# Expert phase: waits around the Vector engine's row-dot reductions and their two scratch PSUM tensors

A Trainium2 kernel in raw Bass, reviewed for correctness before it was run.

## The reference

~~~python
import jax, jax.numpy as jnp
from jax import lax
import numpy as np
D_MODEL = 1024
BATCH = 1
SEQ = 1024
DEPTH = 1
CHUNK = 64
Q_BLOCK = 128
EPS = 1e-6
GLA_HEADS = 4
GLA_DK = 64
GLA_DV = 128
GLA_RANK = 16
GLA_TAU = 16.0
SB_HEADS = 8
SB_DH = 64
MEM_LEN = 256
MEM_HEADS = 4
MEM_DH = D_MODEL // MEM_HEADS
PEER_HEADS = 8
PEER_NKEYS = 128
PEER_N = PEER_NKEYS * PEER_NKEYS
PEER_DQ = 256
PEER_TOPK = 16
PEER_TOK_BLOCK = 128
GLA_QK = GLA_HEADS * GLA_DK
GLA_V = GLA_HEADS * GLA_DV
SB_W = SB_HEADS * SB_DH
MIX_W = GLA_V + SB_W
_SPLIT_SIZES = (GLA_QK, GLA_QK, GLA_V, GLA_V, GLA_RANK, SB_W, SB_W, SB_W)
IN_COLS = sum(_SPLIT_SIZES)
kernel_name = "hybrid_gla_stickbreak_peer_block"
def _rmsnorm(x, g):
    xf = x.astype(jnp.float32)
    y = xf * lax.rsqrt(jnp.mean(xf * xf, axis=-1, keepdims=True) + EPS)
    return (y * g.astype(jnp.float32)).astype(x.dtype)
def _gla(q, k, v, g):
    B_, S_, H, dk = q.shape
    dv = v.shape[-1]
    n = S_ // CHUNK
    def to_chunks(t):
        return t.reshape(B_, n, CHUNK, H, t.shape[-1]).transpose(1, 0, 3, 2, 4)
    qc, kc, vc, gc = (to_chunks(t) for t in (q * (dk ** -0.5), k, v, g))
    causal = jnp.tril(jnp.ones((CHUNK, CHUNK), dtype=bool))
    def step(state, inp):
        q_, k_, v_, g_ = inp
        b = jnp.cumsum(g_.astype(jnp.float32), axis=-2)
        b_last = b[..., -1:, :]
        o_inter = jnp.einsum('bhcd,bhde->bhce', q_ * jnp.exp(b), state)
        diff = b[:, :, :, None, :] - b[:, :, None, :, :]
        decay = jnp.where(causal[:, :, None], jnp.exp(jnp.minimum(diff, 0.0)), 0.0)
        attn = jnp.einsum('bhtd,bhsd,bhtsd->bhts', q_, k_, decay)
        o = o_inter + jnp.einsum('bhts,bhse->bhte', attn, v_)
        new_state = state * jnp.exp(b_last).swapaxes(-1, -2) + jnp.einsum(
            'bhsd,bhse->bhde', k_ * jnp.exp(b_last - b), v_)
        return new_state, o
    state0 = jnp.zeros((B_, H, dk, dv), jnp.float32)
    _, o = lax.scan(step, state0, (qc, kc, vc, gc))
    return o.transpose(1, 0, 3, 2, 4).reshape(B_, S_, H, dv)
def _stick_breaking(q, k, v):
    B_, S_, H, d = q.shape
    qh = q.transpose(0, 2, 1, 3).astype(jnp.float32) * (d ** -0.5)
    kh = k.transpose(0, 2, 1, 3).astype(jnp.float32)
    vh = v.transpose(0, 2, 1, 3).astype(jnp.float32)
    outs = []
    for i in range(S_ // Q_BLOCK):
        start, end = i * Q_BLOCK, (i + 1) * Q_BLOCK
        z = jnp.einsum('bhtd,bhsd->bhts', qh[:, :, start:end], kh[:, :, :end])
        mask = jnp.arange(end)[None, :] < jnp.arange(start, end)[:, None]
        log_1m = jnp.where(mask, jax.nn.log_sigmoid(-z), 0.0)
        suffix = lax.cumsum(log_1m, axis=3, reverse=True) - log_1m
        a = jnp.where(mask, jnp.exp(jax.nn.log_sigmoid(z) + suffix), 0.0)
        outs.append(jnp.einsum('bhts,bhsd->bhtd', a, vh[:, :, :end]))
    o = jnp.concatenate(outs, axis=2)
    return o.transpose(0, 2, 1, 3)
def _mem_xattn(hn, memn, w_q, w_kv, w_o):
    B_, S_, D = hn.shape
    M = memn.shape[1]
    q = (hn @ w_q).reshape(B_, S_, MEM_HEADS, MEM_DH)
    k, v = jnp.split(memn @ w_kv, 2, axis=-1)
    k = k.reshape(B_, M, MEM_HEADS, MEM_DH)
    v = v.reshape(B_, M, MEM_HEADS, MEM_DH)
    s = jnp.einsum('bshd,bmhd->bhsm', q, k).astype(jnp.float32) * (MEM_DH ** -0.5)
    p = jax.nn.softmax(s, axis=-1).astype(v.dtype)
    o = jnp.einsum('bhsm,bmhd->bshd', p, v).reshape(B_, S_, D)
    return o @ w_o
def _peer(xn, w_pq, sub_keys, u, v_emb):
    B_, S_, D = xn.shape
    T = B_ * S_
    H, K = PEER_HEADS, PEER_TOPK
    xt = xn.reshape(T, D)
    q = (xt @ w_pq).reshape(T, H, 2, PEER_DQ // 2)
    s = jnp.einsum('thpd,hpnd->thpn', q, sub_keys).astype(jnp.float32)
    top_s, top_i = lax.top_k(s, K)
    cand_s = top_s[:, :, 0, :, None] + top_s[:, :, 1, None, :]
    cand_i = top_i[:, :, 0, :, None] * PEER_NKEYS + top_i[:, :, 1, None, :]
    best_s, best_j = lax.top_k(cand_s.reshape(T, H, K * K), K)
    expert = jnp.take_along_axis(cand_i.reshape(T, H, K * K), best_j, axis=-1)
    gate = jax.nn.softmax(best_s, axis=-1)
    nb = T // PEER_TOK_BLOCK
    def block(args):
        xb, eb, gb = args
        ub = u[eb]
        act = jax.nn.gelu(jnp.einsum('thkd,td->thk', ub, xb).astype(jnp.float32),
                          approximate=False)
        w = (gb * act).astype(xb.dtype)
        return jnp.einsum('thk,thkd->td', w, v_emb[eb])
    out = lax.map(block, (xt.reshape(nb, PEER_TOK_BLOCK, D),
                          expert.reshape(nb, PEER_TOK_BLOCK, H, K),
                          gate.reshape(nb, PEER_TOK_BLOCK, H, K)))
    return out.reshape(B_, S_, D)
def setup_inputs(seed: int = 0) -> dict:
    key = jax.random.key(seed)
    ks = jax.random.split(key, 24)
    nrm = jax.random.normal
    f32 = jnp.float32
    L, D = DEPTH, D_MODEL
    def gain(k, shape):
        return 1.0 + 0.02 * nrm(k, shape, f32)
    return {
        "x": nrm(ks[0], (BATCH, SEQ, D), f32),
        "mem": nrm(ks[1], (BATCH, MEM_LEN, D), f32),
        "g_mix": gain(ks[2], (L, D)),
        "w_in": nrm(ks[3], (L, D, IN_COLS), f32) * D ** -0.5,
        "w_alpha_up": nrm(ks[4], (L, GLA_RANK, GLA_QK), f32) * GLA_RANK ** -0.5,
        "b_alpha": 0.1 * nrm(ks[5], (L, GLA_QK), f32),
        "g_gla_out": gain(ks[6], (L, GLA_DV)),
        "w_out": nrm(ks[7], (L, MIX_W, D), f32) * MIX_W ** -0.5,
        "g_mem_q": gain(ks[8], (L, D)),
        "g_mem_kv": gain(ks[9], (L, D)),
        "w_mq": nrm(ks[10], (L, D, D), f32) * D ** -0.5,
        "w_mkv": nrm(ks[11], (L, D, 2 * D), f32) * D ** -0.5,
        "w_mo": nrm(ks[12], (L, D, D), f32) * D ** -0.5,
        "g_ffn": gain(ks[13], (L, D)),
        "w_pq": nrm(ks[14], (L, D, PEER_HEADS * PEER_DQ), f32) * D ** -0.5,
        "sub_keys": nrm(ks[15], (L, PEER_HEADS, 2, PEER_NKEYS, PEER_DQ // 2), f32) * (PEER_DQ // 2) ** -0.5,
        "peer_u": nrm(ks[16], (L, PEER_N, D), f32) * D ** -0.5,
        "peer_v": nrm(ks[17], (L, PEER_N, D), f32) * (PEER_HEADS * PEER_TOPK) ** -0.5,
        "g_final": gain(ks[18], (D,)),
    }
def reference(x, mem, g_mix, w_in, w_alpha_up, b_alpha, g_gla_out, w_out,
              g_mem_q, g_mem_kv, w_mq, w_mkv, w_mo, g_ffn, w_pq, sub_keys,
              peer_u, peer_v, g_final):
    B_, S_, D = x.shape
    split_idx = np.cumsum(_SPLIT_SIZES)[:-1].tolist()
    h = x
    for i in range(DEPTH):
        hn = _rmsnorm(h, g_mix[i])
        proj = hn @ w_in[i]
        qg, kg, vg, og, alr, qs, ksb, vs = jnp.split(proj, split_idx, axis=-1)
        log_alpha = jax.nn.log_sigmoid(
            (alr @ w_alpha_up[i] + b_alpha[i]).astype(jnp.float32)) / GLA_TAU
        o_gla = _gla(qg.reshape(B_, S_, GLA_HEADS, GLA_DK),
                     kg.reshape(B_, S_, GLA_HEADS, GLA_DK),
                     vg.reshape(B_, S_, GLA_HEADS, GLA_DV),
                     log_alpha.reshape(B_, S_, GLA_HEADS, GLA_DK))
        o_gla = _rmsnorm(o_gla, g_gla_out[i]).reshape(B_, S_, GLA_V)
        o_gla = o_gla * jax.nn.silu(og.astype(jnp.float32))
        o_sb = _stick_breaking(qs.reshape(B_, S_, SB_HEADS, SB_DH),
                               ksb.reshape(B_, S_, SB_HEADS, SB_DH),
                               vs.reshape(B_, S_, SB_HEADS, SB_DH)).reshape(B_, S_, SB_W)
        mix = jnp.concatenate([o_gla, o_sb], axis=-1).astype(h.dtype)
        h = h + mix @ w_out[i]
        h = h + _mem_xattn(_rmsnorm(h, g_mem_q[i]), _rmsnorm(mem, g_mem_kv[i]),
                           w_mq[i], w_mkv[i], w_mo[i])
        h = h + _peer(_rmsnorm(h, g_ffn[i]), w_pq[i], sub_keys[i], peer_u[i], peer_v[i])
    return _rmsnorm(h, g_final)
_drawn_inputs = setup_inputs
def setup_inputs(seed=0):
    import zlib
    import numpy as np
    out = dict(_drawn_inputs(seed))
    spreads = {}
    factors = {'g_mix': 2.894,
     'b_alpha': 3.241,
     'g_gla_out': 6.735,
     'g_mem_q': 8.0,
     'g_mem_kv': 8.0,
     'g_ffn': 64.0,
     'g_final': 8.446}
    for name, (base, spread) in spreads.items():
        noise = np.random.default_rng([zlib.crc32(name.encode()), seed]).standard_normal(out[name].shape)
        drawn = base * np.exp(spread * noise) if base else spread * noise
        out[name] = __import__('jax').numpy.asarray(drawn.astype(out[name].dtype))
    for name, factor in factors.items():
        out[name] = (out[name] * factor).astype(out[name].dtype)
    return out
~~~

## The kernel before

This version failed with a data race:

~~~text
RaceCondition: Single-core race (core 0)
WRITE(expert_junk1) without proper synchronization with prior op WRITE(expert_junk1) which is DVE instruction #957, but this WRITE is only synchronized with DVE instructions through #956.
Prior Instruction I-9943 : DVE TENSOR_TENSOR_REDUCE wait:S[expert_landed1]>=16 out=[dt.float32@expert_junk1_set:[[1024, 128], [1, 1024]], dt.float32@expert_dot_set+1:[[32, 128], [1, 1]]] in=[dt.float32@expert_rows_set+2048:[[16384, 128], [1, 1024]], dt.float32@expert_xn_set:[[1024, 128], [1, 1024]], 0, 1] isa_opcode=174 verify=True op_name=TENSOR_TENSOR_REDUCE rd1_en=True subdim=0 shape=CustomDveShape.TTSS imm2=0.0 row=1 perf_max=0 stateful=False 
Current Instruction I-9953 : DVE TENSOR_TENSOR_REDUCE wait:S[expert_landed3]>=16 out=[dt.float32@expert_junk1_set:[[1024, 128], [1, 1024]], dt.float32@expert_dot_set+3:[[32, 128], [1, 1]]] in=[dt.float32@expert_rows_set+6144:[[16384, 128], [1, 1024]], dt.float32@expert_xn_set:[[1024, 128], [1, 1024]], 0, 1] isa_opcode=174 verify=True op_name=TENSOR_TENSOR_REDUCE rd1_en=True subdim=0 shape=CustomDveShape.TTSS imm2=0.0 row=1 perf_max=0 stateful=False 
~~~

Parts that the change does not touch are left out, as marked.

~~~python
from contextlib import ExitStack
import concourse.bass as bass
from concourse import mybir
F32 = mybir.dt.float32
F32R = mybir.dt.float32r
U32 = mybir.dt.uint32
ALU = mybir.AluOpType
ACT = mybir.ActivationFunctionType
AX = mybir.AxisListType.X
ds = bass.ds
P = 128
SEQ = 1024
D = 1024
KT = D // P
NB = SEQ // P
HALF = 512
EPS = 1e-6
GLA_HEADS, GLA_DK, GLA_DV, RANK, TAU = 4, 64, 128, 16, 16.0
CHUNK = 64
SUB = 16
NSUB = CHUNK // SUB
SB_HEADS, SB_DH = 8, 64
MEM, MEM_HEADS, MEM_DH = 256, 4, 256
MB = MEM // P
PH, NKEYS, TOPK = 8, 128, 16
EXP_CAP = 80.0
LN_EXP = "natural_log_exp_and_others"
F_QG, F_KG, F_QS, F_KS, NFEAT = 0, 2, 4, 8, 12
T_VG, T_OG, T_VS, NTOK = 0, 1, 2, 3
# ... lines 30 to 42 left out
class Core:
# ... lines 44 to 47 left out
    def sem(self, name):
        self.phase_sems.append(self.nc.alloc_semaphore(name=name))
        return self.phase_sems[-1]
    def end_phase(self):
        self.stale, self.phase_sems = self.phase_sems, []
        for s in self.stale:
            self.nc.release_semaphore(s)
# ... lines 55 to 61 left out
    def sb(self, name, shape, dt=F32, ctx=None):
        return (ctx or self.ctx).enter_context(self.nc.sbuf_tensor(name, shape, dt))
# ... lines 64 to 91 left out
def norm_phase(co, name, tok, nb, gain, feat, rstd, loads=()):
# ... lines 93 to 100 left out
    S = 2
    hi, lo = feat
    with ExitStack() as cx:
# ... lines 104 to 108 left out
        pt = [cx.enter_context(nc.psum_tensor(f"{name}_pt{j}", [P, KT, P], F32)) for j in range(S)]
        junk = [cx.enter_context(nc.psum_tensor(f"{name}_junk{j}", [P, D], F32)) for j in range(2)]
# ... lines 111 to 176 left out
class Weights:
    def __init__(self, co, name, ctx, n, per, piece, raw_slots=4, U=4):
        self.co, self.n, self.per, self.piece, self.R, self.U = co, n, per, piece, raw_slots, U
        sem = lambda what: co.nc.alloc_semaphore(name=f"{name}_{what}")
# ... lines 181 to 222 left out
def feature_gemm_phase(co, name, act_t, width, w, out):
# ... lines 224 to 230 left out
    with ExitStack() as cx:
        banks = [cx.enter_context(nc.psum_tensor(f"{name}_bank{j}", [P, HALF], F32)) for j in range(U * parts)]
# ... lines 233 to 268 left out
def token_gemm_phase(co, name, act_t, nb, w, evac, loads=(), beside=None):
# ... lines 270 to 272 left out
    U = w.U
# ... lines 274 to 276 left out
    KP = KT * P // HALF
    with ExitStack() as cx:
        banks = [cx.enter_context(nc.psum_tensor(f"{name}_bank{j}", [P, HALF], F32)) for j in range(nb)]
# ... lines 280 to 284 left out
        def _(sp):
            def more():
                for dst, src in loads:
                    sp.dma_start(dst, src).then_inc(extra, 16)
            w.loads(sp, more)
            co.fetch_upcoming(sp)
        @block.tensor
# ... lines 292 to 330 left out
def decay_phase(co, act_t, w_alr, w_up, b_alpha, decay):
# ... lines 332 to 337 left out
    with ExitStack() as cx:
# ... lines 339 to 347 left out
        pr = cx.enter_context(nc.psum_tensor("decay_pr", [P, SEQ], F32))
        pg = cx.enter_context(nc.psum_tensor("decay_pg", [P, 2, SEQ], F32))
# ... lines 350 to 407 left out
def gla_phase(co, feat, tok, decay, act_t, w, out):
# ... lines 409 to 416 left out
    NC = P // CHUNK
    HALVES = SEQ // HALF
    with ExitStack() as cx:
# ... lines 420 to 433 left out
        ps = lambda n, shape: cx.enter_context(nc.psum_tensor(n, shape, F32))
# ... lines 435 to 610 left out
def gla_norm_phase(co, heads, tok, ms, gain, mix_t):
# ... lines 612 to 617 left out
    R = NB * GLA_HEADS
    with ExitStack() as cx:
        small = co.sb("glanorm_small", [P, 4, R], ctx=cx)
        g = co.sb("glanorm_gain", [P, 1], ctx=cx)
        pt = [cx.enter_context(nc.psum_tensor(f"glanorm_pt{j}", [P, GLA_HEADS, P], F32)) for j in range(2)]
# ... lines 623 to 677 left out
def stick_phase(co, feat, tok, spare, mix_t, negtri, negone):
# ... lines 679 to 685 left out
    NH = SEQ // HALF
    QB = HALF // P
    S = 4
# ... lines 689 to 691 left out
    N = len(work)
# ... lines 693 to 697 left out
    C = 2
    def upto(flags, n):
        return sum(flags[:n + 1]) if n >= -1 else -sum(flags[n + 1:])
    with ExitStack() as cx:
# ... lines 702 to 710 left out
        pz = [cx.enter_context(nc.psum_tensor(f"stick_pz{j}", [P, HALF], F32)) for j in range(S)]
        po = [[cx.enter_context(nc.psum_tensor(f"stick_po{h}{j}", [P, HALF], F32)) for j in range(NH)] for h in range(2)]
# ... lines 713 to 863 left out
def memory_attention_phase(co, q_t, k_t, v, out_t):
# ... lines 865 to 870 left out
    HD = MEM_DH // P
    with ExitStack() as cx:
# ... lines 873 to 876 left out
        ps = [cx.enter_context(nc.psum_tensor(f"mem_ps{j}", [P, MEM_HEADS, MEM], F32)) for j in range(2)]
        pt = cx.enter_context(nc.psum_tensor("mem_pt", [P, MEM_HEADS * MB, P], F32))
        po = cx.enter_context(nc.psum_tensor("mem_po", [P, KT, P], F32))
# ... lines 880 to 890 left out
        def _(act):
# ... lines 892 to 894 left out
            def exps(b, s):
                act.wait_ge(max_ready, b + 1)
                for h in range(MEM_HEADS):
                    nc.scalar.activation(pr[:, s, h, :], ps[s][:, h, :], ACT.Exp, bias=stat[:, s, 1, h:h + 1],
                                         scale=scale, accum_out=stat[:, s, 2, h:h + 1]).then_inc(probs, 1)
            def body(b, s, more):
                act.wait_ge(turned, b + 1)
                nc.scalar.activation(prt[:, :, :], pt[:, :, :], ACT.Copy).then_inc(turned_sb, 1)
                if more:
                    queries(b + 2, s)
                    exps(b + 2, s)
# ... lines 906 to 911 left out
        def _(pe):
            pe.sem_inc(s_full, 2)
            def attend(b, s):
# ... lines 915 to 919 left out
                last.then_inc(s_full, 1)
            def body(b, s, more):
                pe.wait_ge(normed, b + 1)
                for h in range(MEM_HEADS):
                    for m in range(MB):
                        last = nc.tensor.transpose(pt[:, MB * h + m, :], pr[:, s, h, m * P:(m + 1) * P], co.ident[:, :])
                last.then_inc(turned, 1)
                if more:
                    attend(b + 2, s)
                pe.wait_ge(turned_sb, b + 1)
# ... lines 930 to 944 left out
        def _(dve):
# ... lines 946 to 952 left out
            def norms(b, s):
# ... lines 954 to 956 left out
                nc.vector.tensor_tensor(pr[:, s, :, :], pr[:, s, :, :],
                                        inv.unsqueeze(2).broadcast_to([P, MEM_HEADS, MEM]), ALU.mult).then_inc(normed, 1)
            def body(b, s, more):
                link.restart()
                if more:
                    maxima(b + 2, s)
                dve.wait_ge(o_full, b + 1)
                hi, lo = (o[:, :, ds(b * P, P)] for o in out_t)
                link(nc.vector.tensor_copy(hi, po[:, :, :]))
                low(nc, lo, po[:, :, :], hi).then_inc(o_taken, 1)
                if more:
                    norms(b + 2, s)
            for b in range(2):
# ... lines 970 to 973 left out
def key_scores_phase(co, act_t, w, sub_keys, scores):
    nc = co.nc
    sem = lambda n: co.sem(f"keys_{n}")
    NT = 2 * PH
    w.begin()
    U = w.U
    q_full = w.used
    keys_landed, q_sb, s_full, s_taken = (sem(n) for n in ("keys_landed", "q_sb", "s_full", "s_taken"))
    S = 2
    xh, xl = act_t
    with ExitStack() as cx:
        sk = co.sb("keys_sk", [P, NT, P], ctx=cx)
        qt = co.sb("keys_qt", [P, S, SEQ], ctx=cx)
        pq = [cx.enter_context(nc.psum_tensor(f"keys_pq{j}", [P, SEQ], F32)) for j in range(S)]
        pss = [cx.enter_context(nc.psum_tensor(f"keys_ps{j}", [P, NB, P], F32)) for j in range(S)]
# ... lines 989 to 1042 left out
def expert_phase(co, scores, rstd, uv, g_ffn, g_final, out):
    nc = co.nc
    sem = lambda n: co.sem(f"expert_{n}")
    G = NB * PH
    ROWS = 8
    DG = 4
    Q = 4
    AHEAD = 2
    E = 2 * D
    landed = [sem(f"landed{j}") for j in range(ROWS)]
    (gains_landed, iota_ready, s_ready, best_ready, exp_ready, index_ready, gate_ready, dots, diag_ready, row_used,
     acc_taken, var_ready, guess_ready, out_ready, stored, done, act_done, end_done) = (
        sem(n) for n in ("gains_landed", "iota_ready", "s_ready", "best_ready", "exp_ready", "index_ready", "gate_ready",
                         "dots", "diag_ready", "row_used", "acc_taken", "var_ready", "guess_ready", "out_ready",
                         "stored", "done", "act_done", "end_done"))
    with ExitStack() as cx:
        sb = lambda n, shape, dt=F32: co.sb(f"expert_{n}", shape, dt, ctx=cx)
        ring = sb("rows", [P, ROWS, E])
        rows = [ring[:, j, :] for j in range(ROWS)]
        gf, gl = sb("gffn", [P, D]), sb("gfinal", [P, D])
        xn, hb, ob = sb("xn", [P, D]), sb("hb", [P, D]), sb("ob", [P, D])
        s_in = sb("s_in", [P, 2, 2, NKEYS])
        s_rest = sb("s_rest", [P, 2, NKEYS])
        top = sb("top", [P, 2, TOPK])
        top_i = sb("top_i", [P, 2, TOPK], U32)
        top_f = sb("top_f", [P, 2, TOPK])
        cand = sb("cand", [P, TOPK, TOPK])
        cand_rest = sb("cand_rest", [P, TOPK, TOPK])
        best = sb("best", [P, Q, TOPK])
        best_j = sb("best_j", [P, TOPK], U32)
        pos = sb("pos", [P, 2, TOPK], U32)
        pos_f = sb("pos_f", [P, 2, TOPK])
        iota = sb("iota", [P, TOPK])
        hot = sb("hot", [P, 2, TOPK, TOPK])
        picked = sb("picked", [P, 2, TOPK])
        index = sb("index", [P, Q, TOPK], U32)
        gate = sb("gate", [P, Q, TOPK])
        small = sb("small", [P, 3, Q])
        small2 = sb("small2", [P, 4])
        dot = sb("dot", [P, 2, TOPK])
        wt = sb("wt", [P, 2, 2, TOPK])
        dg = sb("dg", [P, DG, P])
        acc = cx.enter_context(nc.psum_tensor("expert_acc", [P, D], F32))
        junk = [cx.enter_context(nc.psum_tensor(f"expert_junk{j}", [P, D], F32)) for j in range(2)]
        block = cx.enter_context(nc.Block())
        groups = scores.rearrange("p b (h c) n -> p (b h) (c n)", c=2)
        def over_blocks(eng, body):
            body(0, False, False)
            with eng.Fori(1, NB - 1) as b:
                body(b, True, False)
            body(NB - 1, True, True)
        @block.sync
        def _(sp):
            sp.dma_start(gf[:, :], g_ffn.broadcast_to([P, D])).then_inc(gains_landed, 16)
            sp.dma_start(gl[:, :], g_final.broadcast_to([P, D])).then_inc(gains_landed, 16)
            sp.sem_inc(stored, 16)
            with sp.Fori(0, NB) as b:
                wait_alone(co, sp, out_ready, b + 1)
                sp.dma_start(out[ds(b, 1)].rearrange("o p d -> p (o d)"), ob[:, :]).then_inc(stored, 16)
                wait_alone(co, sp, stored, 16 * b + 32)
        @block.gpsimd
        def _(pool):
            co.clear_stale(pool)
            pool.iota(iota[:, :], pattern=[[1, TOPK]], base=0, channel_multiplier=0,
                      allow_small_or_imprecise_dtypes=True).then_inc(iota_ready, 1)
            def group(g, q):
                wait_alone(co, pool, index_ready, g + 1)
                for r in range(TOPK):
                    wait_alone(co, pool, row_used, TOPK * g + r + 1)
                    pool.indirect_dma_start(
                        out=rows[r % ROWS], out_offset=None, in_=uv,
                        in_offset=bass.IndirectOffsetOnAxis(ap=index[:, q, r:r + 1], axis=0),
                        bounds_check=NKEYS * NKEYS - 1, oob_is_err=False).then_inc(landed[r % ROWS], 16)
            def body(b, more, last):
                for h in range(PH):
                    group(PH * b + h, h % Q)
            over_blocks(pool, body)
        @block.vector
        def _(dve):
            LOWEST = -3.0e38
            count = [0]
            def put(ins):
                count[0] += 1
                ins.then_inc(done, 1)
                return count[0]
            def have(n):
                dve.wait_ge(done, n)
            def restart():
                have(count[0])
                dve.sem_clear(done)
                count[0] = 0
            flat = lambda x: x[:, :, :].rearrange("p a b -> p (a b)")
            def select(g, q, i2):
                S = [s_in[:, i2, c, :] for c in range(2)]
                R = [s_rest[:, c, :] for c in range(2)]
                lo, hi = slice(0, 8), slice(8, 16)
                wait_alone(co, dve, s_ready, g + 1)
                m = [put(nc.vector.max(top[:, c, lo], S[c])) for c in range(2)]
                yield
                for c in range(2):
                    have(m[c])
                    put(nc.vector.max_index(top_i[:, c, lo], top[:, c, lo], S[c]))
                yield
                r = [put(nc.vector.match_replace(R[c], top[:, c, lo], S[c], LOWEST)) for c in range(2)]
                yield
                for c in range(2):
                    have(r[c])
                    m[c] = put(nc.vector.max(top[:, c, hi], R[c]))
                yield
                for c in range(2):
                    have(m[c])
                    i = put(nc.vector.max_index(top_i[:, c, hi], top[:, c, hi], R[c]))
                yield
                n = put(nc.vector.tensor_tensor(cand[:, :, :], top[:, 0, :].unsqueeze(2).broadcast_to([P, TOPK, TOPK]),
                                                top[:, 1, :].unsqueeze(1).broadcast_to([P, TOPK, TOPK]), ALU.add))
                have(i)
                put(nc.vector.tensor_copy(top_f[:, :, :], top_i[:, :, :]))
                yield
                have(n)
                n = put(nc.vector.max(best[:, q, lo], flat(cand)))
                yield
                have(n)
                put(nc.vector.max_index(best_j[:, lo], best[:, q, lo], flat(cand)))
                n = put(nc.vector.match_replace(flat(cand_rest), best[:, q, lo], flat(cand), LOWEST))
                yield
                have(n)
                n = put(nc.vector.max(best[:, q, hi], flat(cand_rest)))
                put(nc.vector.tensor_scalar(small[:, 0, q:q + 1], best[:, q, 0:1], -1.0, None, ALU.mult))
                yield
                have(n)
                n = put(nc.vector.max_index(best_j[:, hi], best[:, q, hi], flat(cand_rest)))
                yield
                have(n)
                dve.sem_inc(best_ready, 1)
                put(nc.vector.tensor_scalar(pos[:, 0, :], best_j[:, :], 4, None, ALU.logical_shift_right))
                n = put(nc.vector.tensor_scalar(pos[:, 1, :], best_j[:, :], TOPK - 1, None, ALU.bitwise_and))
                yield
                have(n)
                n = put(nc.vector.tensor_copy(pos_f[:, :, :], pos[:, :, :]))
                yield
                have(n)
                for c in range(2):
                    n = put(nc.vector.tensor_tensor(hot[:, c, :, :],
                                                    pos_f[:, c, :].unsqueeze(2).broadcast_to([P, TOPK, TOPK]),
                                                    iota[:, :].unsqueeze(1).broadcast_to([P, TOPK, TOPK]), ALU.is_equal))
                yield
                for c in range(2):
                    have(n - 1 + c)
                    m[c] = put(nc.vector.tensor_tensor(hot[:, c, :, :], hot[:, c, :, :],
                                                       top_f[:, c, :].unsqueeze(1).broadcast_to([P, TOPK, TOPK]), ALU.mult))
                yield
                have(m[1])
                n = put(nc.vector.tensor_reduce(picked[:, :, :], hot[:, :, :, :], AX, ALU.add))
                have(n)
                n = put(nc.vector.scalar_tensor_tensor(index[:, q, :], picked[:, 0, :], float(NKEYS), picked[:, 1, :],
                                                       ALU.mult, ALU.add))
                yield
                have(n)
                dve.sem_inc(index_ready, 1)
                wait_alone(co, dve, exp_ready, g + 1)
                n = put(nc.vector.reciprocal(small[:, 2, q:q + 1], small[:, 1, q:q + 1]))
                have(n)
                nc.vector.tensor_scalar(gate[:, q, :], best[:, q, :], small[:, 2, q:q + 1], None, ALU.mult)\
                    .then_inc(gate_ready, 1)
                yield
            def finish(b):
                ms, var, tmp, y = (small2[:, j:j + 1] for j in range(4))
                dve.wait_ge(row_used, TOPK * PH * (b + 1) + ROWS)
                nc.vector.tensor_copy(hb[:, :], acc[:, :]).then_inc(acc_taken, 1)
                yield
                yield
                dve.wait_ge(acc_taken, b + 2)
                n = put(nc.vector.tensor_tensor_reduce(ob[:, :], hb[:, :], hb[:, :], 1.0, 0.0, ALU.mult, ALU.add, ms))
                yield
                have(n)
                nc.vector.tensor_scalar(var, ms, 1.0 / D, EPS, ALU.mult, ALU.add).then_inc(var_ready, 1)
                yield
                yield
                yield
                dve.wait_ge(guess_ready, b + 1)
                for _ in range(2):
                    n = put(nc.vector.tensor_tensor(tmp, y, y, ALU.mult))
                    have(n)
                    n = put(nc.vector.tensor_tensor(tmp, tmp, var, ALU.mult))
                    have(n)
                    yield
                    n = put(nc.vector.tensor_scalar(tmp, tmp, -0.5, 1.5, ALU.mult, ALU.add))
                    have(n)
                    n = put(nc.vector.tensor_tensor(y, y, tmp, ALU.mult))
                    have(n)
                    yield
                nc.vector.scalar_tensor_tensor(ob[:, :], hb[:, :], y, gl[:, :], ALU.mult, ALU.mult).then_inc(out_ready, 1)
                yield
            def body(b, more, last):
                have(count[0])
                if more:
                    dve.wait_ge(dots, TOPK * PH * b)
                else:
                    dve.wait_ge(gains_landed, 32)
                n = put(nc.vector.scalar_tensor_tensor(xn[:, :], co.H[:, ds(b, 1), :].rearrange("p o d -> p (o d)"),
                                                       rstd[:, ds(b, 1)], gf[:, :], ALU.mult, ALU.mult))
                have(n)
                for h in range(PH):
                    g = PH * b + h
                    restart()
                    chosen = None if last and h >= PH - AHEAD else select(g + AHEAD, (h + AHEAD) % Q, h % 2)
                    ended = None
                    for r in range(TOPK):
                        dve.wait_ge(landed[r % ROWS], 16 * (TOPK // ROWS * g + r // ROWS + 1))
                        nc.vector.tensor_tensor_reduce(junk[r % 2][:, :], rows[r % ROWS][:, 0:D], xn[:, :], 1.0, 0.0,
                                                       ALU.mult, ALU.add, dot[:, h % 2, r:r + 1]).then_inc(dots, 1)
                        if chosen:
                            next(chosen)
                        if more and h == 0:
                            if r == 1:
                                dve.wait_ge(stored, 16 * b)
                                ended = finish(b - 1)
                            elif r > 1:
                                next(ended, None)
            dve.wait_ge(iota_ready, 1)
            for g in range(AHEAD):
                for _ in select(g, g, g):
                    pass
                restart()
            over_blocks(dve, body)
            for _ in finish(NB - 1):
                pass
        @block.scalar
        def _(act):
            link = Chain(act, act_done)
            def scores_in(g, s):
                nc.scalar.activation(s_in[:, s, :, :].rearrange("p c n -> p (c n)"),
                                     groups[:, ds(g, 1), :].rearrange("p o n -> p (o n)"), ACT.Copy).then_inc(s_ready, 1)
            def exps(g, q):
                act.wait_ge(best_ready, g + 1)
                nc.scalar.activation(best[:, q, :], best[:, q, :], ACT.Exp, bias=small[:, 0, q:q + 1],
                                     accum_out=small[:, 1, q:q + 1]).then_inc(exp_ready, 1)
            def finish(b):
                act.preload_act_table_set(LN_EXP)
                act.wait_ge(var_ready, b + 1)
                link(nc.scalar.activation(small2[:, 2:3], small2[:, 1:2], ACT.Ln))
                nc.scalar.activation(small2[:, 3:4], small2[:, 2:3], ACT.Exp, scale=-0.5).then_inc(guess_ready, 1)
            def body(b, more, last):
                for h in range(PH):
                    g, q, s = PH * b + h, h % Q, h % 2
                    link.restart()
                    act.wait_ge(gate_ready, g + 1)
                    for r in range(TOPK):
                        if r == 2 and not (last and h >= PH - AHEAD - 1):
                            act.wait_ge(index_ready, g + AHEAD)
                            scores_in(g + AHEAD + 1, (h + AHEAD + 1) % 2)
                        if r == 12 and not (last and h >= PH - AHEAD):
                            exps(g + AHEAD, (h + AHEAD) % Q)
                        if r == 7 and h == 0 and more:
                            finish(b - 1)
                        act.wait_ge(dots, TOPK * g + r + 1)
                        link(nc.scalar.activation(wt[:, s, 0, r:r + 1], dot[:, s, r:r + 1], ACT.Gelu))
                        link(nc.scalar.activation(wt[:, s, 1, r:r + 1], wt[:, s, 0, r:r + 1], ACT.Copy,
                                                  scale=gate[:, q, r:r + 1]))
                        act.wait_ge(row_used, TOPK * g + r + 1 + ROWS - DG)
                        nc.scalar.activation(dg[:, r % DG, :], co.ident[:, :], ACT.Copy,
                                             scale=wt[:, s, 1, r:r + 1]).then_inc(diag_ready, 1)
            scores_in(0, 0)
            scores_in(1, 1)
            exps(0, 0)
            act.wait_ge(index_ready, 1)
            scores_in(2, 0)
            exps(1, 1)
            over_blocks(act, body)
            finish(NB - 1)
        @block.tensor
        def _(pe):
            pe.sem_inc(row_used, ROWS)
            def body(b, more, last):
                if more:
                    pe.wait_ge(acc_taken, b)
                for h in range(2):
                    nc.tensor.matmul(acc[:, h * HALF:(h + 1) * HALF], co.ident[:, :],
                                     co.H[:, ds(b, 1), h * HALF:(h + 1) * HALF].rearrange("p o d -> p (o d)"),
                                     start=True, stop=False, skip_group_check=True)
                for g in range(PH):
                    for r in range(TOPK):
                        pe.wait_ge(diag_ready, TOPK * PH * b + (TOPK * g + r + 1))
                        for h in range(2):
                            last_mm = nc.tensor.matmul(acc[:, h * HALF:(h + 1) * HALF], dg[:, r % DG, :],
                                                       rows[r % ROWS][:, D + h * HALF:D + (h + 1) * HALF],
                                                       start=False, stop=False, skip_group_check=True)
                        last_mm.then_inc(row_used, 1)
            over_blocks(pe, body)
    co.end_phase()
def program(nc, a, out):
    with ExitStack() as ctx:
        co = Core(nc, ctx)
        co.steps = ctx.enter_context(nc.semaphore("steps"))
        co.ident = co.sb("ident", [P, P])
        co.H = co.sb("H", [P, NB, D])
        gains = co.sb("gains", [P, 4, KT])
        rstd = co.sb("rstd", [P, NB])
        def halves(name, width, cx):
            return [co.sb(f"{name}_{part}", [P, KT, width], F32R, ctx=cx) for part in ("hi", "lo")]
        mix = ctx.enter_context(ExitStack())
        negtri, negone = co.sb("negtri", [P, P], ctx=mix), co.sb("negone", [P, P], ctx=mix)
        prep = ctx.enter_context(nc.semaphore("prep"))
        gl = ctx.enter_context(nc.semaphore("gl"))
        with nc.Block() as block:
            @block.gpsimd
            def _(pool):
                pool.memset(co.ident[:, :], 0.0).then_inc(prep, 1)
                pool.memset(negone[:, :], -1.0).then_inc(prep, 1)
                pool.memset(negtri[:, :], -1.0).then_inc(prep, 1)
                pool.wait_ge(prep, 3)
                pool.affine_select(out=negtri[:, :], in_=negtri[:, :], compare_op=ALU.is_ge, fill=0.0,
                                   base=0, pattern=[[-1, P]], channel_multiplier=1).then_inc(prep, 1)
                pool.affine_select(out=co.ident[:, :], in_=co.ident[:, :], compare_op=ALU.not_equal, fill=1.0,
                                   base=0, pattern=[[-1, P]], channel_multiplier=1).then_inc(prep, 1)
            @block.sync
            def _(sp):
                sp.dma_start(gains[:, :, :], a['gains'][:, :, :]).then_inc(gl, 16)
                sp.wait_ge(gl, 16)
        xv = a['x'].rearrange("(b p) d -> p b d", p=P)
        loads = [(co.H[:, 2 * j:2 * j + 2, :], xv[:, 2 * j:2 * j + 2, :]) for j in range(4)]
        def pieces(name, n, per, src, cx, **kw):
            return Weights(co, name, cx, n, per, lambda m: src[ds(m, 1)].rearrange("o p c -> p (o c)"), **kw)
        HS = SEQ // HALF
        with mix:
            x_t = halves("x_t", SEQ, mix)
            with ExitStack() as cx:
                heads = co.sb("heads", [P, 1, NB, HALF], ctx=cx)
                def keep(dst):
                    return lambda c, b, bank: nc.vector.tensor_copy(dst[:, ds(c, 1), b, :].rearrange("p o c -> p (o c)"),
                                                                    bank[:, :])
                with ExitStack() as gl:
                    feat = co.sb("feat", [P, F_QS, SEQ], ctx=gl)
                    with ExitStack() as wx:
                        w_values = pieces("values_w", 4, NB, a['w_tok'][0:4], wx).ahead()
                        norm_phase(co, "mixnorm", co.H, NB, gains[:, 0, :], x_t, rstd[:, :], loads=loads)
                        w_feat = pieces("feat_w", F_QS, HS, a['w_feat'][0:F_QS], wx, raw_slots=2).ahead()
                        token_gemm_phase(co, "glavalues", x_t, NB, w_values, keep(heads))
                        feature_gemm_phase(co, "glafeat", x_t, SEQ, w_feat, feat)
                    decay = co.sb("decay", [P, 2, SEQ], ctx=gl)
                    w_stick = pieces("stick_w", NFEAT - F_QS, HS, a['w_feat'][F_QS:NFEAT], gl, raw_slots=2, U=2).ahead()
                    decay_phase(co, x_t, a['w_alr'], a['w_up'], a['b_alpha'], decay)
                    gla_phase(co, feat, heads, decay, x_t, w_stick, co.H)
                tok = co.sb("tok", [P, NTOK - 1, NB, HALF], ctx=cx)
                with ExitStack() as nrm:
                    sq = co.sb("heads_sq", [P, NB, HALF], ctx=nrm)
                    ms = co.sb("heads_ms", [P, NB * GLA_HEADS], ctx=nrm)
                    def squares(link):
                        o = heads[:, 0, :, :]
                        link(nc.vector.tensor_tensor(sq[:, :, :], o, o, ALU.mult))
                        link(nc.vector.tensor_reduce(ms[:, :], sq[:, :, :].rearrange("p b (h e) -> p (b h) e", e=GLA_DV),
                                                     AX, ALU.add))
                    token_gemm_phase(co, "mixtok", x_t, NB, pieces("tok_w", 4 * (NTOK - 1), NB, a['w_tok'][4:4 * NTOK], nrm),
                                     keep(tok), beside=squares)
                    gla_norm_phase(co, heads, tok, ms[:, :], a['g_gla'], x_t)
                stick_phase(co, co.H, tok, heads[:, 0, :, :], x_t, negtri, negone)
            def add(c, b, bank):
                h = co.H[:, b, ds(c * HALF, HALF)]
                return nc.vector.tensor_tensor(h, h, bank[:, :], ALU.add)
            w_out = pieces("out_w", KT, NB, a['w_out'], mix)
            token_gemm_phase(co, "mixout", x_t, NB, w_out, add, loads=loads)
        with ExitStack() as mem:
            k_t = co.sb("k_t", [P, KT, MEM], ctx=mem)
            v_m = co.sb("v_m", [P, MB, D], ctx=mem)
            with ExitStack() as kv:
                m_tok = co.sb("m_tok", [P, MB, D], ctx=kv)
                m_t = halves("m_t", MEM, kv)
                w_mk = pieces("mk_w", KT, 1, a['w_mk'], kv).ahead()
                norm_phase(co, "memnorm", m_tok, MB, gains[:, 2, :], m_t, rstd[:, 0:MB],
                           loads=[(m_tok[:, :, :], a['mem'].rearrange("(b p) d -> p b d", p=P))])
                w_mv = pieces("mv_w", KT, MB, a['w_mv'], kv).ahead()
                feature_gemm_phase(co, "memk", m_t, MEM, w_mk, k_t)
                token_gemm_phase(co, "memv", m_t, MB, w_mv,
                                 lambda c, b, bank: nc.vector.tensor_copy(v_m[:, b, ds(c * HALF, HALF)], bank[:, :]))
            y_t = halves("y_t", SEQ, mem)
            with ExitStack() as cx:
                q_t = co.sb("q_t", [P, KT, SEQ], ctx=cx)
                with ExitStack() as wx:
                    w_mq = pieces("mq_w", KT, HS, a['w_mq'], wx, raw_slots=2).ahead()
                    norm_phase(co, "qnorm", co.H, NB, gains[:, 1, :], y_t, rstd[:, :])
                    feature_gemm_phase(co, "memq", y_t, SEQ, w_mq, q_t)
                w_mo = pieces("mo_w", KT, NB, a['w_mo'], cx, raw_slots=2).ahead()
                memory_attention_phase(co, q_t, k_t, v_m, y_t)
                token_gemm_phase(co, "memout", y_t, NB, w_mo, add)
        scores = co.sb("scores", [P, NB, 2 * PH, NKEYS])
        with ExitStack() as cx:
            z_t = halves("z_t", SEQ, cx)
            w_pq = pieces("pq_w", 2 * PH, 1, a['w_pq'], cx, raw_slots=2).ahead()
            norm_phase(co, "ffnnorm", co.H, NB, gains[:, 3, :], z_t, rstd[:, :])
            key_scores_phase(co, z_t, w_pq, a['sub_keys'], scores)
        expert_phase(co, scores[:, :, :, :], rstd, a['uv'], a['g_ffn'], a['g_final'],
                     out.rearrange("(b p) d -> b p d", p=P))
def kernel(**inputs):
    import numpy as np
    import concourse.bacc as bacc
    from concourse.bass_utils import run_bass_kernel_spmd
    i = {k: np.asarray(v) for k, v in inputs.items()}
    def by_feature(v):
        return v.reshape(-1, P).T
    def column_tiles(w, width):
        n, parts = w.shape[1] // width, width // P
        return w.reshape(parts, KT // parts, P, n, width).transpose(3, 0, 2, 1, 4).reshape(n * parts, P, KT * P)
    w_in = i["w_in"][0]
    bounds = np.cumsum([GLA_HEADS * GLA_DK, GLA_HEADS * GLA_DK, GLA_HEADS * GLA_DV, GLA_HEADS * GLA_DV, RANK,
                        SB_HEADS * SB_DH, SB_HEADS * SB_DH])
    qg, kg, vg, og, alr, qs, ks, vs = np.split(w_in, bounds, axis=1)
    w_mkv = i["w_mkv"][0]
    arrays = {
        "x": i["x"][0],
# ... lines 1452 to 1472 left out
    a = {k[3:]: nc.dram_tensor(k, v.shape, mybir.dt.from_np(v.dtype), kind="ExternalInput").ap()
         for k, v in arrays.items()}
    out = nc.dram_tensor("out_0", (SEQ, D), F32, kind="ExternalOutput").ap()
# ... lines 1476 to 1479 left out
~~~

## The change

The expert phase computes one dot product per gathered row with `tensor_tensor_reduce`, discarding the elementwise product into two alternating PSUM scratch tensors. The change makes each reduction wait on the `dots` semaphore until the reduction two places earlier has finished, so a scratch tensor is free before it is written again. Only the first two reductions of the whole phase skip the wait. The one-reduction slack is meant to keep the Vector engine running without a full drain between rows.

~~~diff
--- before.py
+++ after.py
@@ -1247,8 +1247,10 @@
                     restart()
                     chosen = None if last and h >= PH - AHEAD else select(g + AHEAD, (h + AHEAD) % Q, h % 2)
                     ended = None
                     for r in range(TOPK):
+                        if more or h or r >= 2:
+                            wait_alone(co, dve, dots, TOPK * g + (r - 1))
                         dve.wait_ge(landed[r % ROWS], 16 * (TOPK // ROWS * g + r // ROWS + 1))
                         nc.vector.tensor_tensor_reduce(junk[r % 2][:, :], rows[r % ROWS][:, 0:D], xn[:, :], 1.0, 0.0,
                                                        ALU.mult, ALU.add, dot[:, h % 2, r:r + 1]).then_inc(dots, 1)
                         if chosen:
~~~

## The check

The check is the build for the chip, then a run in the instruction-level simulator with its race detector on. The run must end, and the outputs must be finite and agree with the reference within bounds. The ways it can end:

A. it passes
B. a data race: two accesses to the same memory (SBUF, PSUM or DRAM) that nothing orders, a PSUM bank conflict among them
C. a semaphore race: a wait that different increments can meet, or an increment or clear that is not ordered with a wait and can change what the wait sees
D. deadlock or hang: instructions wait on each other for ever, whether the build finds the cycle, the simulator stops, or the run times out
E. NaN or inf turns up in an output or on the way
F. wrong values: finite, but they differ from the reference by more than the check allows
G. a read of memory that was never written or still holds another tile's data, or an access out of bounds
H. the build refuses the kernel: no space, an operand or instruction that the hardware rules do not allow, or a check of the builder such as low-precision accumulation
I. the chip stops the program with an error

## The review, before the run

**The reported race (`junk`).** Number the reductions k = 16g + r. Reduction k writes `junk[r % 2]`, last written by k-2; TOPK is even, so parity holds across groups. Having k-2 complete means `dots >= k-1`, which is `TOPK * g + (r - 1)`. For the reported pair, k=3 waits for 2 and so covers k=1. The guard `if more or h or r >= 2` skips only k=0 and k=1. DVE itself makes every `dots` increment earlier in its queue, so this wait cannot block. At b≥1, h=0, r=0 the value is 128b-1, a register expression with a negative constant. `finish(b - 1)` already uses negative offsets, so this should build.

**`dot`, `rows`, `dg`.** Safe.
- A row load waits `row_used >= k+1`. With the initial 8, PE has then consumed rows through k-8, and that follows ACT's and DVE's reads.
- `dot` is reused after 32 rows, so the same chain covers it.
- `dg` waits `k+5`, so PE has used k-4, exactly DG=4 back.
- `landed` values are 16·(2g + r//8 + 1), with one load in flight per slot.

**Selection scratch.** Safe. Each dependent step has `have(...)`, and `restart()` drains before clearing `done`. The `done` count at loop entry matches the count at the back edge. `best`, `gate` and `index` rotate over Q=4 and are ordered through `best_ready`, `exp_ready`, `index_ready`, `gate_ready` and `landed`. Select takes 16 steps: `best_ready` rises at r=10, before ACT needs it at r=12, and `exp_ready` is needed only at r=15. There is no cycle here.

**`xn`.** Rewritten after `dots >= 128*b`, so all readers are done. Safe.

**PSUM.** `acc` takes two banks and `junk` four, which fits. No other engine touches `junk`.

**`acc_taken`: the least trusted place.** The only increment in the phase is `nc.vector.tensor_copy(hb[:, :], acc[:, :]).then_inc(acc_taken, 1)`, once per `finish`. Nothing seeds it, unlike `row_used` and `stored`, which get an initial `sem_inc`. After the copy in `finish(b)` the value is therefore b+1.

PE agrees with an unseeded count. Block b waits `pe.wait_ge(acc_taken, b)`, which means blocks 0 to b-1 have been copied out. But `finish(b)` then executes `dve.wait_ge(acc_taken, b + 2)`.

Trace block 1, h=0:
- r=1 passes `stored >= 16` and creates `finish(0)`.
- r=2 waits `row_used >= 136`. PE reaches this after block 0, because all 128 dots are issued and ACT's `best_ready` and `index_ready` waits are met. The copy brings `acc_taken` to 1.
- r=3 only yields.
- r=4 waits `acc_taken >= 2`.

The next increment belongs to `finish(1)`, later in the same blocked DVE queue. DVE stops for ever. ACT then stops in block 1 for lack of `dots`, PE stops for lack of `diag_ready`, Pool stops on `row_used`, and SP stops on `out_ready`. The right threshold is b+1. The earlier run stopped in the first group, before any `finish`, so it says nothing about this wait.

**A second fault further on.** The tail `for _ in finish(NB - 1): pass` rewrites `ob` without waiting on `stored`. The last wait is 16·7 = 112, which covers stores 0 to 5, while store 6 needs 128. No other engine passes SP's completion to DVE. That is an unordered write against a DMA read, but it lies after the hang.

**Numerics.** The change does not alter arithmetic, and the outputs are never reached.

Chances: A 3%, B 7%, C 1%, D 85%, E 0.5%, F 1%, G 0.5%, H 1.5%, I 0.5%.

Forecast: D

## The result

The version deadlocked.

~~~text
DeadlockException: Deadlock detected!
simulate(): machine quiescent with 17 timeline(s) still parked — deadlock:
  core 0 I-10989: parked on SemWait { wait: SyncWait { sync_type: semaphore, id: 138, ant_name: Some("expert_acc_taken"), wait_mode: sem_ge_reg, wait_value: None, wait_reg: Some("DVE_tmp_10986") }, receive_overhead_ns: 7 }
  core 0 I-10991: parked on DeviceAcquire { device: Engine { engine: DVE, component: WAIT_STAGE }, role: OTHER, parts: DeviceParts { mask: 65535, mode: 0 } }
  core 0 I-14222: parked on SemWait { wait: SyncWait { sync_type: semaphore, id: 135, ant_name: Some("expert_dots"), wait_mode: sem_ge_reg, wait_value: None, wait_reg: Some("Activation_tmp_14174") }, receive_overhead_ns: 8 }
  core 0 I-14224: parked on DeviceAcquire { device: Engine { engine: Activation, component: WAIT_STAGE }, role: OTHER, parts: DeviceParts { mask: 65535, mode: 0 } }
  core 0 I-14227: parked on DeviceAcquire { device: Engine { engine: Activation, component: WAIT_STAGE }, role: OTHER, parts: DeviceParts { mask: 65535, mode: 0 } }
  core 0 I-16888: parked on DeviceAcquire { device: Engine { engine: PE, component: WAIT_STAGE }, role: OTHER, parts: DeviceParts { mask: 65535, mode: 0 } }
  core 0 I-16888: parked on SemWait { wait: SyncWait { sync_type: semaphore, id: 136, ant_name: Some("expert_diag_ready"), wait_mode: sem_ge_reg, wait_value: None, wait_reg: Some("PE_tmp_16885") }, receive_overhead_ns: 29 }
  core 0 I-16889: parked on DeviceAcquire { device: Engine { engine: PE, component: WAIT_STAGE }, role: OTHER, parts: DeviceParts { mask: 65535, mode: 0 } }
  core 0 I-16891: parked on DeviceAcquire { device: Engine { engine: PE, component: WAIT_STAGE }, role: OTHER, parts: DeviceParts { mask: 65535, mode: 0 } }
  core 0 I-18310: parked on DeviceAcquire { device: Engine { engine: DVE, component: WAIT_STAGE }, role: OTHER, parts: DeviceParts { mask: 65535, mode: 0 } }
  core 0 I-7522: parked on SemWait { wait: SyncWait { sync_type: semaphore, id: 166, ant_name: Some("expert_out_ready"), wait_mode: sem_ge_reg, wait_value: None, wait_reg: Some("SP_tmp_7519") }, receive_overhead_ns: 0 }
  core 0 I-8311: parked on SemWait { wait: SyncWait { sync_type: semaphore, id: 137, ant_name: Some("expert_row_used"), wait_mode: sem_ge_reg, wait_value: None, wait_reg: Some("Pool_tmp_8308") }, receive_overhead_ns: 8 }
  Core 0: DVE waits for an instruction of its own.
  The program has branches, so an instruction said to be still to come may never run.
[cut]
~~~

## The repair

A later version passed the same check. Against the failing version:

~~~diff
--- before.py
+++ after.py
@@ -1205,19 +1205,20 @@
                 nc.vector.tensor_scalar(gate[:, q, :], best[:, q, :], small[:, 2, q:q + 1], None, ALU.mult)\
                     .then_inc(gate_ready, 1)
                 yield
             def finish(b):
                 ms, var, tmp, y = (small2[:, j:j + 1] for j in range(4))
                 dve.wait_ge(row_used, TOPK * PH * (b + 1) + ROWS)
                 nc.vector.tensor_copy(hb[:, :], acc[:, :]).then_inc(acc_taken, 1)
                 yield
                 yield
-                dve.wait_ge(acc_taken, b + 2)
+                dve.wait_ge(acc_taken, b + 1)
+                dve.wait_ge(stored, 16 * (b + 1))
                 n = put(nc.vector.tensor_tensor_reduce(ob[:, :], hb[:, :], hb[:, :], 1.0, 0.0, ALU.mult, ALU.add, ms))
                 yield
                 have(n)
                 nc.vector.tensor_scalar(var, ms, 1.0 / D, EPS, ALU.mult, ALU.add).then_inc(var_ready, 1)
                 yield
                 yield
                 yield
                 dve.wait_ge(guess_ready, b + 1)
                 for _ in range(2):
@@ -1251,19 +1252,18 @@
                         if more or h or r >= 2:
                             wait_alone(co, dve, dots, TOPK * g + (r - 1))
                         dve.wait_ge(landed[r % ROWS], 16 * (TOPK // ROWS * g + r // ROWS + 1))
                         nc.vector.tensor_tensor_reduce(junk[r % 2][:, :], rows[r % ROWS][:, 0:D], xn[:, :], 1.0, 0.0,
                                                        ALU.mult, ALU.add, dot[:, h % 2, r:r + 1]).then_inc(dots, 1)
                         if chosen:
                             next(chosen)
                         if more and h == 0:
                             if r == 1:
-                                dve.wait_ge(stored, 16 * b)
                                 ended = finish(b - 1)
                             elif r > 1:
                                 next(ended, None)
             dve.wait_ge(iota_ready, 1)
             for g in range(AHEAD):
                 for _ in select(g, g, g):
                     pass
                 restart()
             over_blocks(dve, body)
~~~

## Which parts matter

Each of these was run through the same check:

- only the part of the repair at lines 1214 to 1214 (from `dve.wait_ge(acc_taken, b + 2)`) of the failing version: passed the check
- only the part of the repair at lines 1260 to 1260 (from `dve.wait_ge(stored, 16 * b)`) of the failing version: deadlocked, as before

## Why

**Fault.** The lines are in `finish`. In code order, `finish(b)` waits for `row_used`, issues `nc.vector.tensor_copy(hb[:, :], acc[:, :]).then_inc(acc_taken, 1)`, then yields twice, then executes `dve.wait_ge(acc_taken, b + 2)`. That copy is the only increment of `acc_taken` in the phase, and nothing seeds it. After the copy of `finish(b)` the count is b+1, so the wait asks for one more than exists.

The next increment is the copy of `finish(b + 1)`. It stands in the next block's code, later in the same Vector queue. The waiter comes first and the holder is behind it, so the Vector engine waits for an instruction it can never reach. The tool says so: "DVE waits for an instruction of its own."

**Where it stops.** Block 0 has `more` false, so no `finish` runs there. On the first loop trip, b = 1:
- r = 1 creates `finish(0)`.
- r = 2 waits for `row_used` 128 + 8 = 136 and issues the copy, which takes `acc_taken` to 1.
- r = 3 only reaches the second `yield`.
- r = 4 issues its reduction, and `finish(0)` then waits for `acc_taken` to reach 2.

The first trip cannot be passed, so it is the one that parked. The tool shows a register-valued wait on `expert_acc_taken`, which fits a wait inside the loop and not the constant one in the tail.

The other engines stop behind it. The Scalar engine lacks `expert_dots`, the Tensor engine lacks `expert_diag_ready`, Pool lacks `expert_row_used` and SP lacks `expert_out_ready`. The Tensor engine had passed its own `pe.wait_ge(acc_taken, b)` with 1, which fits a count from an unseeded zero.

**The change under review.** The new `wait_alone(co, dve, dots, TOPK * g + (r - 1))` is not the cause. It stays in the version that passed. It let the run get past the first group, where the earlier race had stopped it, and the older fault then showed.

**Repair.** `dve.wait_ge(acc_taken, b + 1)` cures the deadlock. It waits exactly for this block's copy, so `hb` is complete before the sum of squares reads it. Seeding `acc_taken` with 1 would also release this wait. It would, however, let the Tensor engine start a block before the previous sum was copied out (not run).

The runs of parts agree. The part at line 1214 alone passed. The part at line 1260 alone, which removes `dve.wait_ge(stored, 16 * b)`, deadlocked as before, so it has nothing to do with the result.

The added `dve.wait_ge(stored, 16 * (b + 1))` guards something else. Within the loop it asks the same value as the removed line, since `finish(b - 1)` yields 16·b. The gain is in the tail: `finish(NB - 1)` rewrites `ob`, and store 6 is finished only at 128, while the old code had waited for no more than 112.

**Not settled.** The passing part holds both new lines. No run shows `b + 1` without the `stored` wait, so whether the detector would then report a race on `ob` is not run.

## On a chip

Yes, by the code: the count needed is raised only by a later instruction of the engine that waits, so a chip would stop there too. In the Trainium skill, "Debugging Trainium Hangs" lists an unsatisfiable set of semaphore waits as a cause of kernel hangs, which end in the execution timeout. No run on a chip is shown.

## The review in hindsight

The review was right, and the step that decided it was counting increments for each semaphore in the phase: "Nothing seeds it, unlike `row_used` and `stored`, which get an initial `sem_inc`." It then checked the count against the second user, `pe.wait_ge(acc_taken, b)`. This showed that the wait in `finish` was the odd one out and the seed was not missing.

The trip trace to r = 4 of block 1 and the list of engines that stop behind it match the parked semaphore waits in the printed part of the tool's message. It also observed that the earlier race had stopped the run before any `finish`, so that report vouched for nothing later in the phase.

The unguarded rewrite of `ob` in the tail, named as a second fault, is covered by a line the repair adds, though no run isolates it. No real flaw stands out.

## What to carry to other kernels

When a run stopped early, the code after that point is untested, so a repair of the first report calls for a fresh count of the semaphores further on. For each semaphore, write down the seed, every increment and every clear, then compare each wait's value with the count at that point in program order. A wait that needs an increment issued later by the same engine can never end. When one semaphore has two waiters, check that both count from the same start before deciding whether the seed or the threshold is wrong.
